# Output stage of a raw-Bass hybrid layer: how the post-norm statistics, gated copies, residual loads and result stores are scheduled

A Trainium2 kernel in raw Bass, reviewed for correctness before it was run.

## The reference

~~~python
import jax, jax.numpy as jnp
from jax import lax
import numpy as np
D_MODEL = 2048
BATCH = 1
SEQ = 128
DEPTH = 1
DEC_BATCH = 1
DEC_SEQ = 512
PAST_LEN = 128
GRID_W = 64
A_HEADS = 16
A_KV_HEADS = 4
A_GROUP = A_HEADS // A_KV_HEADS
A_HEAD_DIM = 64
A_WIDTH = A_HEADS * A_HEAD_DIM
A_KV_WIDTH = A_KV_HEADS * A_HEAD_DIM
WINDOW = 128
BLOCK = 128
ROPE_BASE = 10000.0
M_HEADS = 4
M_HEAD_DIM = 256
M_WIDTH = M_HEADS * M_HEAD_DIM
M_CHUNK = 64
EPS = 1e-6
NEG_INF = -1e30
SPLITS = (A_WIDTH, A_KV_WIDTH, A_KV_WIDTH, A_WIDTH,
          M_WIDTH, M_WIDTH, M_WIDTH, M_WIDTH, M_WIDTH, 4 * M_HEADS,
          D_MODEL, D_MODEL)
IN_WIDTH = sum(SPLITS)
kernel_name = 'hybrid_mlstm_swa_diffusion_step'
def rmsnorm(x, w):
    xf = x.astype(jnp.float32)
    y = xf * lax.rsqrt(jnp.mean(xf * xf, axis=-1, keepdims=True) + EPS)
    return (y * w.astype(jnp.float32)).astype(x.dtype)
def modulation(cvec, w_ada, b_ada):
    mod = jax.nn.silu(cvec) @ w_ada + b_ada
    shift, scale, gate = jnp.split(mod[:, None, :], 3, axis=-1)
    return shift, scale, gate
def split_proj(u, w_in):
    cuts = np.cumsum(SPLITS)[:-1].tolist()
    return jnp.split(u @ w_in, cuts, axis=-1)
def axial_rope(x):
    T = x.shape[1]
    n_rows = T // GRID_W
    rows = jnp.repeat(jnp.arange(n_rows, dtype=jnp.float32), GRID_W)
    cols = jnp.tile(jnp.arange(GRID_W, dtype=jnp.float32), n_rows)
    half = A_HEAD_DIM // 2
    nf = half // 2
    inv_freq = ROPE_BASE ** (-jnp.arange(nf, dtype=jnp.float32) / nf)
    bshape = (1, T) + (1,) * (x.ndim - 3) + (nf,)
    def rotate(xh, pos):
        ang = (pos[:, None] * inv_freq[None, :]).reshape(bshape)
        cos, sin = jnp.cos(ang), jnp.sin(ang)
        x1, x2 = xh[..., :nf], xh[..., nf:]
        return jnp.concatenate([x1 * cos - x2 * sin, x1 * sin + x2 * cos], axis=-1)
    xf = x.astype(jnp.float32)
    out = jnp.concatenate([rotate(xf[..., :half], rows), rotate(xf[..., half:], cols)], axis=-1)
    return out.astype(x.dtype)
def sink_softmax(s, sink):
    m = jnp.maximum(jnp.max(s, axis=-1, keepdims=True), sink)
    p = jnp.exp(s - m)
    return p / (jnp.sum(p, axis=-1, keepdims=True) + jnp.exp(sink - m))
def context_attention(q, k, v, sink):
    B, S = q.shape[:2]
    s = jnp.einsum('bqkgd,bskd->bkgqs', q, k).astype(jnp.float32) * (A_HEAD_DIM ** -0.5)
    sk = sink.astype(jnp.float32).reshape(1, A_KV_HEADS, A_GROUP, 1, 1)
    p = sink_softmax(s, sk).astype(v.dtype)
    o = jnp.einsum('bkgqs,bskd->bqkgd', p, v)
    return o.reshape(B, S, A_WIDTH)
def latent_attention(q, k, v, ck, cv, sink):
    B, T = q.shape[:2]
    nb = T // BLOCK
    scale = A_HEAD_DIM ** -0.5
    qb = q.reshape(B, nb, BLOCK, A_KV_HEADS, A_GROUP, A_HEAD_DIM)
    pad = ((0, 0), (BLOCK, BLOCK), (0, 0), (0, 0))
    def band(a):
        ap = jnp.pad(a, pad).reshape(B, nb + 2, BLOCK, A_KV_HEADS, A_HEAD_DIM)
        return jnp.concatenate([ap[:, :-2], ap[:, 1:-1], ap[:, 2:]], axis=2)
    kb, vb = band(k), band(v)
    qpos = jnp.arange(nb)[:, None] * BLOCK + jnp.arange(BLOCK)[None, :]
    kpos = (jnp.arange(nb)[:, None] - 1) * BLOCK + jnp.arange(3 * BLOCK)[None, :]
    kp = kpos[:, None, :]
    allowed = (jnp.abs(kp - qpos[:, :, None]) <= WINDOW) & (kp >= 0) & (kp < T)
    s_loc = jnp.einsum('bnqkgd,bnskd->bnkgqs', qb, kb).astype(jnp.float32) * scale
    s_loc = jnp.where(allowed[None, :, None, None], s_loc, NEG_INF)
    s_ctx = jnp.einsum('bnqkgd,bpkd->bnkgqp', qb, ck).astype(jnp.float32) * scale
    s = jnp.concatenate([s_loc, s_ctx], axis=-1)
    sk = sink.astype(jnp.float32).reshape(1, 1, A_KV_HEADS, A_GROUP, 1, 1)
    p = sink_softmax(s, sk).astype(v.dtype)
    nloc = 3 * BLOCK
    o = (jnp.einsum('bnkgqs,bnskd->bnqkgd', p[..., :nloc], vb)
         + jnp.einsum('bnkgqp,bpkd->bnqkgd', p[..., nloc:], cv))
    return o.reshape(B, T, A_WIDTH)
def mlstm_scan(q, k, v, log_i, log_f, C0, n0, m0):
    B, T, H, D = q.shape
    L = M_CHUNK
    nc = T // L
    def to_chunks(a):
        return jnp.moveaxis(a.reshape((B, nc, L) + a.shape[2:]), 1, 0)
    xs = tuple(to_chunks(a) for a in (q, k, v, log_i, log_f))
    tri = jnp.tril(jnp.ones((L, L), dtype=bool))
    def step(carry, inp):
        C, n, m = carry
        qc, kc, vc, ic, fc = inp
        b = jnp.cumsum(fc, axis=1)
        logD = b[:, :, None, :] - b[:, None, :, :] + ic[:, None, :, :]
        logD = jnp.where(tri[None, :, :, None], logD, -jnp.inf)
        inter = b + m[:, None, :]
        mt = jnp.maximum(inter, jnp.max(logD, axis=2))
        Dm = jnp.exp(logD - mt[:, :, None, :])
        sc = jnp.einsum('bthd,bshd->btsh', qc, kc) * Dm
        w_inter = jnp.exp(inter - mt)
        num = (jnp.einsum('btsh,bshd->bthd', sc, vc)
               + w_inter[..., None] * jnp.einsum('bthk,bhkv->bthv', qc, C))
        den = jnp.sum(sc, axis=2) + w_inter * jnp.einsum('bthk,bhk->bth', qc, n)
        h = num / jnp.maximum(jnp.abs(den), jnp.exp(-mt))[..., None]
        bL = b[:, -1, :]
        logw = bL[:, None, :] - b + ic
        m_new = jnp.maximum(bL + m, jnp.max(logw, axis=1))
        w = jnp.exp(logw - m_new[:, None, :])
        decay = jnp.exp(bL + m - m_new)
        C_new = decay[..., None, None] * C + jnp.einsum('bsh,bshk,bshv->bhkv', w, kc, vc)
        n_new = decay[..., None] * n + jnp.einsum('bsh,bshk->bhk', w, kc)
        return (C_new, n_new, m_new), h
    (C, n, m), hs = lax.scan(step, (C0, n0, m0), xs)
    h = jnp.moveaxis(hs, 0, 1).reshape(B, T, H, D)
    return h, C, n, m
def head_norm(h, w):
    B, T = h.shape[:2]
    mu = jnp.mean(h, axis=-1, keepdims=True)
    var = jnp.mean(jnp.square(h - mu), axis=-1, keepdims=True)
    y = (h - mu) * lax.rsqrt(var + EPS)
    return y.reshape(B, T, M_WIDTH) * w.astype(jnp.float32)
def mlstm_branch(mq, mk, mv, mo, mz, mg, b_gates, norm_w, C0, n0, m0):
    B, T = mq.shape[:2]
    def heads(a):
        return a.reshape(B, T, M_HEADS, M_HEAD_DIM).astype(jnp.float32)
    q, k, v = heads(mq), heads(mk) * (M_HEAD_DIM ** -0.5), heads(mv)
    g = mg.astype(jnp.float32) + b_gates.astype(jnp.float32)
    i_f, f_f, i_b, f_b = jnp.split(g, 4, axis=-1)
    C0, n0, m0 = C0.astype(jnp.float32), n0.astype(jnp.float32), m0.astype(jnp.float32)
    h_f, C_f, n_f, m_f = mlstm_scan(q, k, v, i_f, jax.nn.log_sigmoid(f_f), C0[:, 0], n0[:, 0], m0[:, 0])
    def fl(a):
        return jnp.flip(a, axis=1)
    h_b, C_b, n_b, m_b = mlstm_scan(fl(q), fl(k), fl(v), fl(i_b), fl(jax.nn.log_sigmoid(f_b)),
                                    C0[:, 1], n0[:, 1], m0[:, 1])
    h = head_norm(h_f + fl(h_b), norm_w).astype(mq.dtype)
    y = h * jax.nn.sigmoid(mo) * jax.nn.silu(mz)
    C = jnp.stack([C_f, C_b], axis=1)
    n = jnp.stack([n_f, n_b], axis=1)
    m = jnp.stack([m_f, m_b], axis=1)
    return y, C, n, m
def mixer_layer(x, shift, scale, gate, w_in, b_gates, mlstm_norm_w, attn_sink, w_proj_a, w_proj_b,
                w_out, norm_pre_w, norm_post_w, C0, n0, m0, ctx_kv):
    B, T = x.shape[:2]
    u = rmsnorm(x, norm_pre_w) * (1 + scale) + shift
    aq, ak, av, az, mq, mk, mv, mo, mz, mg, ga, gb = split_proj(u, w_in)
    q = aq.reshape(B, T, A_KV_HEADS, A_GROUP, A_HEAD_DIM)
    k = ak.reshape(B, T, A_KV_HEADS, A_HEAD_DIM)
    v = av.reshape(B, T, A_KV_HEADS, A_HEAD_DIM)
    if ctx_kv is None:
        att = context_attention(q, k, v, attn_sink)
    else:
        att = latent_attention(axial_rope(q), axial_rope(k), v, ctx_kv[0], ctx_kv[1], attn_sink)
    y_b = att * jax.nn.silu(az)
    y_a, C, n, m = mlstm_branch(mq, mk, mv, mo, mz, mg, b_gates, mlstm_norm_w, C0, n0, m0)
    merged = jax.nn.sigmoid(ga) * (y_a @ w_proj_a) + jax.nn.sigmoid(gb) * (y_b @ w_proj_b)
    out = rmsnorm(merged @ w_out, norm_post_w)
    return x + gate * out, (k, v, C, n, m)
def setup_inputs(seed: int = 0) -> dict:
    key = jax.random.key(seed)
    ks = jax.random.split(key, 20)
    f32 = jnp.float32
    def nrm(k, shape, scale=1.0):
        return jax.random.normal(k, shape, f32) * scale
    H = M_HEADS
    forget_bias = jnp.linspace(3.0, 6.0, H, dtype=f32)
    zeros_h = jnp.zeros((H,), f32)
    b_gates = nrm(ks[13], (DEPTH, 4 * H), 0.01) + jnp.concatenate([zeros_h, forget_bias, zeros_h, forget_bias])[None, :]
    return {
        'x_prompt': nrm(ks[0], (BATCH, SEQ, D_MODEL)),
        'x_sample': nrm(ks[1], (DEC_BATCH, DEC_SEQ, D_MODEL)),
        'cache_k': nrm(ks[2], (DEC_BATCH, DEPTH, PAST_LEN, A_KV_HEADS, A_HEAD_DIM)),
        'cache_v': nrm(ks[3], (DEC_BATCH, DEPTH, PAST_LEN, A_KV_HEADS, A_HEAD_DIM)),
        'state_C': nrm(ks[4], (DEC_BATCH, DEPTH, 2, M_HEADS, M_HEAD_DIM, M_HEAD_DIM), 0.1),
        'state_n': nrm(ks[5], (DEC_BATCH, DEPTH, 2, M_HEADS, M_HEAD_DIM), 0.1),
        'state_m': nrm(ks[6], (DEC_BATCH, DEPTH, 2, M_HEADS)),
        'c': nrm(ks[7], (DEC_BATCH, D_MODEL)),
        'c_ctx': nrm(ks[8], (D_MODEL,)),
        'w_ada': nrm(ks[9], (DEPTH, D_MODEL, 3 * D_MODEL), 0.5 * D_MODEL ** -0.5),
        'b_ada': nrm(ks[10], (DEPTH, 3 * D_MODEL), 0.02),
        'norm_pre_w': 1.0 + nrm(ks[11], (DEPTH, D_MODEL), 0.02),
        'norm_post_w': 1.0 + nrm(ks[12], (DEPTH, D_MODEL), 0.02),
        'w_in': nrm(ks[14], (DEPTH, D_MODEL, IN_WIDTH), D_MODEL ** -0.5),
        'b_gates': b_gates,
        'mlstm_norm_w': 1.0 + nrm(ks[15], (DEPTH, M_WIDTH), 0.02),
        'attn_sink': nrm(ks[16], (DEPTH, A_HEADS), 0.5),
        'w_proj_a': nrm(ks[17], (DEPTH, M_WIDTH, D_MODEL), M_WIDTH ** -0.5),
        'w_proj_b': nrm(ks[18], (DEPTH, A_WIDTH, D_MODEL), A_WIDTH ** -0.5),
        'w_out': nrm(ks[19], (DEPTH, D_MODEL, D_MODEL), D_MODEL ** -0.5),
    }
def reference(x_prompt, x_sample, cache_k, cache_v, state_C, state_n, state_m, c, c_ctx,
              w_ada, b_ada, norm_pre_w, norm_post_w, w_in, b_gates, mlstm_norm_w, attn_sink,
              w_proj_a, w_proj_b, w_out):
    yp, ys = x_prompt, x_sample
    Bp = x_prompt.shape[0]
    out_k, out_v, out_C, out_n, out_m = [], [], [], [], []
    for l in range(DEPTH):
        sh_p, sc_p, gt_p = modulation(c_ctx[None, :], w_ada[l], b_ada[l])
        zC = jnp.zeros((Bp, 2, M_HEADS, M_HEAD_DIM, M_HEAD_DIM), jnp.float32)
        zn = jnp.zeros((Bp, 2, M_HEADS, M_HEAD_DIM), jnp.float32)
        zm = jnp.zeros((Bp, 2, M_HEADS), jnp.float32)
        yp, (k_l, v_l, C_l, n_l, m_l) = mixer_layer(
            yp, sh_p, sc_p, gt_p, w_in[l], b_gates[l], mlstm_norm_w[l], attn_sink[l],
            w_proj_a[l], w_proj_b[l], w_out[l], norm_pre_w[l], norm_post_w[l], zC, zn, zm, None)
        out_k.append(k_l)
        out_v.append(v_l)
        out_C.append(C_l.astype(x_prompt.dtype))
        out_n.append(n_l.astype(x_prompt.dtype))
        out_m.append(m_l.astype(x_prompt.dtype))
        sh_s, sc_s, gt_s = modulation(c, w_ada[l], b_ada[l])
        ys, _ = mixer_layer(
            ys, sh_s, sc_s, gt_s, w_in[l], b_gates[l], mlstm_norm_w[l], attn_sink[l],
            w_proj_a[l], w_proj_b[l], w_out[l], norm_pre_w[l], norm_post_w[l],
            state_C[:, l], state_n[:, l], state_m[:, l], (cache_k[:, l], cache_v[:, l]))
    return (yp, ys, jnp.stack(out_k, axis=1), jnp.stack(out_v, axis=1), jnp.stack(out_C, axis=1),
            jnp.stack(out_n, axis=1), jnp.stack(out_m, axis=1))
_drawn_inputs = setup_inputs
def setup_inputs(seed=0):
    import zlib
    import numpy as np
    out = dict(_drawn_inputs(seed))
    spreads = {}
    factors = {'state_n': 4.036,
     'state_m': 2.704,
     'norm_post_w': 24.817,
     'mlstm_norm_w': 24.791,
     'attn_sink': 33.924,
     'cache_k': 5.813,
     'cache_v': 4.86}
    for name, (base, spread) in spreads.items():
        noise = np.random.default_rng([zlib.crc32(name.encode()), seed]).standard_normal(out[name].shape)
        drawn = base * np.exp(spread * noise) if base else spread * noise
        out[name] = __import__('jax').numpy.asarray(drawn.astype(out[name].dtype))
    for name, factor in factors.items():
        out[name] = (out[name] * factor).astype(out[name].dtype)
    return out
~~~

## The kernel before

This version passed the check below.

Parts that the change does not touch are left out, as marked.

~~~python
from contextlib import ExitStack
import numpy as np
import concourse.bass as bass
from concourse import mybir
F32 = mybir.dt.float32
F32R = mybir.dt.float32r
ALU = mybir.AluOpType
ACT = mybir.ActivationFunctionType
AX_X = mybir.AxisListType.X
P = 128
D = 2048
KT = D // P
LAT, CTX = 512, 128
TOK = LAT + CTX
HALF_TOK = TOK // 2
NB = LAT // P
A_HEADS, KV_HEADS, HD = 16, 4, 64
M_HEADS, MD = 4, 256
EPS = 1e-6
NEG = -1e30
SCALE = HD ** -0.5
KSCALE = MD ** -0.5
COL_M = 2560
COL_SCAN = 7680
COL_MERGE = 7696
RB_K, RB_V, RB_Z = 8, 10, 12
RB_MQ, RB_MK, RB_MV, RB_MO, RB_MZ = 20, 28, 36, 44, 52
RB_SCAN, RB_GA, RB_GB = 60, 61, 77
RB_ALL = 93
T_L0, T_L1, T_L2, T_MERGE, T_OUT, T_END = 5, 21, 69, 93, 109, 125
L1_TILES, L2_TILES = 12, 6
ADA_USES = 16
C_IDENT, C_TRIF, C_TRIB, C_PERM, C_BAND, C_COS, C_SIN, C_END = 0, 128, 256, 384, 512, 2048, 2560, 3072
# ... lines 34 to 65 left out
def hybrid_layer(nc, x_prompt, x_sample, cache_k, cache_v, state_C, state_n, state_m, c, c_ctx, w_ada, b_ada,
                 norm_pre_w, norm_post_w, w_in, b_gates, mlstm_norm_w, attn_sink, w_proj_a, w_proj_b, w_out,
                 constants, y_prompt, y_sample, new_k, new_v, new_C, new_n, new_m):
    proj = nc.dram_tensor("proj_dram", (RB_ALL * P, TOK), F32, kind="Internal").ap()
    rrow = nc.dram_tensor("rrow_dram", (2 * M_HEADS, TOK), F32, kind="Internal").ap()
    gsum = nc.dram_tensor("gsum_dram", (P, 2 * D), F32, kind="Internal").ap()
# ... lines 72 to 76 left out
    with ExitStack() as ctx:
        def sb(name, shape, dt=F32):
            return ctx.enter_context(nc.sbuf_tensor(name, shape, dt))
        def sem(name):
            return ctx.enter_context(nc.semaphore(name))
        bank = [ctx.enter_context(nc.psum_tensor(f"bank{i}", [P, 512], F32)) for i in range(8)]
        ab = bank[4:8]
        XH = sb("XH", [P, KT, TOK], F32R)
        XL = sb("XL", [P, KT, TOK], F32R)
        Y = sb("Y", [P, KT, TOK])
        RAW = sb("RAW", [P, 4, 1024])
        WH = sb("WH", [P, 2, 1024], F32R)
        WL = sb("WL", [P, 2, 1024], F32R)
        OUTS = sb("OUTS", [P, 2, TOK])
        CK = sb("CK", [P, 384])
        ROWS = sb("ROWS", [88, P])
        VC = sb("VC", [P, 88])
        MODS = sb("MODS", [P, 32, 2])
        SCL = sb("SCL", [P, KT, 2])
        ONES = sb("ONES", [P, P])
        SS = sb("SS", [P, 5])
        RSTD = sb("RSTD", [P, 5])
        COLS = sb("COLS", [P, 5, 100])
        COLH = sb("COLH", [P, 5, 4])
        M0B = sb("M0B", [P, 2, M_HEADS])
        M0H = sb("M0H", [P, 2])
        MNH = sb("MNH", [P, 2])
        ENM = sb("ENM", [P, 5, 2])
        DEN = sb("DEN", [P, 2])
        ZERO = sb("ZERO", [P, 8])
        HP = sb("HP", [P, 1])
        WORK = sb("WORK", [P, 11500])
# ... lines 109 to 117 left out
        GI, GF, GT, GB, GM = (work(TOK) for _ in range(5))
        BIAS = work(2)
        M0R = work(1)
        TA = work(TOK)
        AR = work(2048, "p (s n) -> p s n", s=2)
        SQ = AR.rearrange("p s n -> p (s n)")
        MR = work(1024, "p (u n) -> p u n", u=2)
        cursor[0] = 11500 - 2 * D
        GACC = work(2 * D, "p (v n) -> p v n", v=2)
        cursor[0] = 0
        AC = work(C_END - C_PERM)
# ... lines 129 to 131 left out
        QT = work(2 * TOK, "p (c t) -> p c t", c=2)
        ZT = work(2 * TOK, "p (c t) -> p c t", c=2)
        KK = work(1024)
        VVT = work(TOK)
        VA = work(6 * HD, "p (b d) -> p b d", b=6)
        CKG = work(2 * HD)
        KO = work(HD)
        SINK = work(4)
        PR = work(2 * 2 * 512, "p (u e s) -> p u e s", u=2, e=2)
        EZ = PR.rearrange("p u e s -> p (u e s)")[:, 0:2 * TOK]
        PT = work(2 * 512, "p (e s) -> p e s", e=2)
        OB = work(2 * HD)
        RT = work(512)
        MX = work(8)
        NM, SE, RSUM, RDEN = MX[:, 0:2], MX[:, 2:4], MX[:, 4:6], MX[:, 6:8]
        MXR = work(2)
        attention_end = cursor[0]
        cursor[0] = 0
        MQ = work(2 * TOK, "p (c t) -> p c t", c=2)
        mk_at = cursor[0]
        MK = work(2 * TOK, "p (c t) -> p c t", c=2)
        mv_at = cursor[0]
        MVT = work(2 * TOK, "p (c t) -> p c t", c=2)
        QSF = WORK[:, mk_at:mk_at + 2 * LAT].rearrange("p (c t) -> p c t", c=2)
        PF = WORK[:, mv_at:mv_at + 1280]
        VT = work(5 * 257, "p (b d) -> p b d", b=5)
        KP = work(MD)
        KW = work(2 * MD, "p (r d) -> p r d", r=2)
        CA = work(2 * 2 * 257, "p (r c d) -> p r c d", r=2, c=2)
        RB = work(2 * TOK, "p (r t) -> p r t", r=2)
        HH = RB.rearrange("p r t -> p (r t)").rearrange("p (b d) -> p b d", b=5)
        QSB = work(2 * LAT, "p (c t) -> p c t", c=2)
        PB = work(1280)
        PP = work(2 * P, "p (r t) -> p r t", r=2)
        BNS = work(30, "p (b s) -> p b s", b=5)
        MVAR = work(10, "p (b s) -> p b s", b=5)
        MRS = work(5)
        QS, PM = [QSF, QSB], [PF, PB]
        cursor[0] = 0
        GAB = work(2 * 2 * TOK, "p (u g t) -> p u g t", u=2, g=2)
        MT = work(2 * TOK, "p (g t) -> p g t", g=2)
        cursor[0] = 0
        GW = work(2 * D, "p (g n) -> p g n", g=2)
        xr_at = cursor[0]
        XR = work(3 * D, "p (u n) -> p u n", u=3)
        GS = WORK[:, xr_at:xr_at + 2 * D].rearrange("p (v n) -> p v n", v=2)
        NPW = WORK[:, xr_at + 2 * D:xr_at + 3 * D]
        SSQ = work(20, "p (b n) -> p b n", b=5)
        SQS = work(512)
        OR = Y[:, :, :].rearrange("p k t -> p (k t)").rearrange("p (b n) -> p b n", b=5)
        XT = OR
        rows_in, const_in, x_in, aconst_in = sem("rows_in"), sem("const_in"), sem("x_in"), sem("aconst_in")
        m0_in, mnull = sem("m0_in"), sem("mnull")
        raw_in = [sem(f"raw_in{i}") for i in range(4)]
        gada_in = [sem(f"gada_in{i}") for i in range(2)]
        mr_zero = sem("mr_zero")
        silu_e, silu_done, rows_t, vc_done = sem("silu_e"), sem("silu_done"), sem("rows_t"), sem("vc_done")
        ada_used, ada_row, ada_t, ada_out = sem("ada_used"), sem("ada_row"), sem("ada_t"), sem("ada_out")
        gada_used, gacc_init, gacc_stored = sem("gada_used"), sem("gacc_init"), sem("gacc_stored")
        gacc_zero, gs_in, ones_set = sem("gacc_zero"), sem("gs_in"), sem("ones_set")
        sq_done, ms_done, rstd_done, xn_done = sem("sq_done"), sem("ms_done"), sem("rstd_done"), sem("xn_done")
        scl_done, xt_psum, u_done, u_hi, u_lo = sem("scl_done"), sem("xt_psum"), sem("u_done"), sem("u_hi"), sem("u_lo")
        hi_done, lo_done, w_used = sem("hi_done"), sem("lo_done"), sem("w_used")
        out_ready = sem("out_ready")
        spilled = [sem(f"spilled{i}") for i in range(2)]
        scan_zero, scan_in, scan_t, scan_e, scan_ln, scan_rows, scan_stored = (
            sem(n) for n in ("scan_zero", "scan_in", "scan_t", "scan_e", "scan_ln", "scan_rows", "scan_stored"))
        cols_psum, cols_done = sem("cols_psum"), sem("cols_done")
        pads_zero, att_in, prep_psum, roped, kv_out, kvo_ready, ez_done = (
            sem(n) for n in ("pads_zero", "att_in", "prep_psum", "roped", "kv_out", "kvo_ready", "ez_done"))
        s_psum, neg_max, probs, probs_t, probs_t_sb, o_psum, o_ready, ot_psum, yb_done = (
            sem(n) for n in ("s_psum", "neg_max", "probs", "probs_t", "probs_t_sb", "o_psum", "o_ready", "ot_psum",
                             "yb_done"))
        ones_col, ml_in, ml_gates_in, ml_vt, ml_vt_sb, ml_s, ml_pre, ml_decay, ml_p, ml_sp, ml_pp, ml_w, ml_qs, ml_kw = (
            sem(n) for n in ("ones_col", "ml_in", "ml_gates_in", "ml_vt", "ml_vt_sb", "ml_s", "ml_pre", "ml_decay", "ml_p",
                             "ml_sp", "ml_pp", "ml_w", "ml_qs", "ml_kw"))
        ml_uf, ml_ufd, ml_ub, ml_ubd, ml_up, ml_upd, ml_cb, ml_cbd, ml_state_out = (
            sem(n) for n in ("ml_uf", "ml_ufd", "ml_ub", "ml_ubd", "ml_up", "ml_upd", "ml_cb", "ml_cbd", "ml_state_out"))
        ml_var, ml_rs, ml_h, ml_ht, ml_eg, ml_ya = (
            sem(n) for n in ("ml_var", "ml_rs", "ml_h", "ml_ht", "ml_eg", "ml_ya"))
        y_hi, y_lo, sig_in = sem("y_hi"), sem("y_lo"), [sem("sig_in0"), sem("sig_in1")]
        sig_done, merged = sem("sig_done"), sem("merged")
        m_hi, m_lo, gw_psum, gw_done = sem("m_hi"), sem("m_lo"), sem("gw_psum"), sem("gw_done")
        o_copied, o_sq, o_ms, o_root, o_y, stored = (
            sem(n) for n in ("o_copied", "o_sq", "o_ms", "o_root", "o_y", "stored"))
        xr_in = [sem(f"xr_in{i}") for i in range(3)]
        act_chain, dve_chain, pool_chain = sem("act_chain"), sem("dve_chain"), sem("pool_chain")
        block = ctx.enter_context(nc.Block())
        @block.sync
        def _(sp):
            sp.dma_start(CK[:, :], constants[:, 0:C_PERM]).then_inc(const_in, 16)
            for r0, src, n in ((0, c[0], 16), (16, c_ctx, 16), (32, norm_pre_w[0], 16), (48, b_ada[0, 0:4096], 32),
                               (80, mlstm_norm_w[0], 8)):
                sp.dma_start(ROWS[r0:r0 + n, :], src.rearrange("(r p) -> r p", p=P)).then_inc(rows_in, 16)
            def ada_chunk(ch):
                for q in range(8):
                    if not (isinstance(ch, int) and q < 4):
                        sp.wait_ge(ada_used, 8 * ch + (q - 3))
                    sp.dma_start(RAW[:, q % 4, :].rearrange("p (k n) -> p k n", k=2),
                                 w_ada_v[:, 2 * q:2 * q + 2, bass.ds(512 * ch, 512)]).then_inc(raw_in[q % 4], 16)
            ada_chunk(0)
            for b in range(5):
                src = x_sample[0, b * P:(b + 1) * P, :] if b < NB else x_prompt[0]
                sp.dma_start(XT[:, b, :], src).then_inc(x_in, 16)
            with sp.Fori(1, 8) as ch:
                ada_chunk(ch)
            def w_half(g_base, g, slot, src, k=8):
                if g_base is not None:
                    sp.wait_ge(lo_done, g_base)
                sp.dma_start(RAW[:, slot, :].rearrange("p (k n) -> p k n", k=k), src).then_inc(raw_in[slot], 16)
            def in_tile(t, i, col):
                for x in range(2):
                    g = 2 * t + x
                    slot = g % 4
                    if isinstance(i, int) and g + i < 4:
                        sp.wait_ge(ada_used, 64 + g - 3)
                        lo = None
                    else:
                        lo = 2 * i + (g - 3)
                    w_half(lo, g, slot, w_in_v[:, 8 * x:8 * x + 8, bass.ds(col, P)])
# ... lines 252 to 265 left out
            l0_body(0)
            sp.wait_ge(scan_stored, 16 * 4)
            sp.wait_ge(cols_done, 1)
            sp.dma_start(AC, constants[:, C_PERM:C_END]).then_inc(aconst_in, 16)
# ... lines 270 to 291 left out
            with sp.Fori(0, 4) as g:
                for k in range(L1_TILES):
# ... lines 294 to 297 left out
                    if k == 4:
                        sp.wait_ge(kvo_ready, g + 1)
                        sp.dma_start(new_k[0, 0, :, g, :], KO).then_inc(kv_out, 16)
                        sp.dma_start(new_v[0, 0, :, g, :], VA[:, NB, :]).then_inc(kv_out, 16)
            with sp.Fori(0, 4) as h:
                def states_out(r):
# ... lines 304 to 308 left out
                def head_loads():
# ... lines 310 to 313 left out
                    sp.wait_ge(ml_state_out, 128 * h + 16)
                    for dst, rb in ((MVT, RB_MV), (MK, RB_MK), (MQ, RB_MQ)):
                        sp.dma_start(dst, proj[bass.ds(2 * P * h + rb * P, 2 * P), :]
                                     .rearrange("(c p) t -> p c t", p=P)).then_inc(ml_in, 16)
                    for r in range(2):
# ... lines 319 to 330 left out
                states_out(0)
                sp.wait_ge(ml_cbd, h + 1)
                states_out(1)
            with sp.Fori(0, 8) as i:
                for k in range(2):
                    for x, wv in ((0, w_pa_v), (1, w_pb_v)):
                        g = 2 * (T_MERGE + k) + x
                        w_half(4 * i + (g - 3), g, g % 4, wv[:, :, bass.ds(P * k + 2 * P * i, P)])
            with sp.Fori(0, 4) as n:
                for q in range(8):
                    g = 2 * T_OUT + q
                    w_half(8 * n + (g - 3), g, g % 4, w_out_v[:, 2 * q:2 * q + 2, bass.ds(512 * n, 512)], k=2)
            sp.wait_ge(stored, 16 * 5)
            sp.wait_ge(kv_out, 16 * 8 + 16)
            sp.wait_ge(ml_state_out, 16 * 8 * M_HEADS + 16)
        @block.gpsimd
        def _(pool):
            chain = Chain(pool, pool_chain)
            nc.gpsimd.memset(HP[:, :], -0.5).then_inc(mnull, 1)
            for n, (s, used) in enumerate(((yb_done, 1), (kv_out, 16), (ml_ya, 1), (ml_state_out, 16),
                                           (merged, 1), (o_sq, 1))):
                nc.gpsimd.memset(ZERO[:, n:n + 1], 0.0).then_inc(s, used)
            nc.gpsimd.memset(MR, 0.0).then_inc(mr_zero, 1)
            pool.dma_start(M0B[:, :, :].rearrange("p r h -> p (r h)"),
                           state_m[0, 0].rearrange("r h -> (r h)").partition_broadcast(P)).then_inc(m0_in, 16)
            def spill(t, i, row):
                pool.wait_ge(out_ready, i + (t + 1))
                pool.dma_start(proj[bass.ds(row * P, P), :], OUTS[:, t % 2, :]).then_inc(spilled[t % 2], 16)
            nc.gpsimd.memset(ONES[:, :], 1.0).then_inc(ones_set, 1)
            nc.gpsimd.memset(GACC, 0.0).then_inc(gacc_zero, 1)
            pool.wait_ge(gacc_zero, 1)
            for v in range(2):
                pool.dma_start(GACC[0:1, v, :], b_ada[0:1, 4096:6144]).then_inc(gacc_init, 16)
            for a in (GI, GF, TA):
                chain.link(nc.gpsimd.memset(a[0:100, :], 0.0))
            chain.link(nc.gpsimd.memset(BIAS[0:36, :], 0.0))
            chain.link(nc.gpsimd.memset(M0R[0:36, :], 0.0))
            for r, tile, col in ((0, GI, 0), (4, GF, 1), (8, GI, 0), (12, GF, 1)):
                at = 32 * (r // 8)
                pool.dma_start(BIAS[at:at + 4, col:col + 1],
                               b_gates[0, r:r + 4].rearrange("(p o) -> p o", o=1)).then_inc(scan_in, 16)
            for r in range(2):
                pool.dma_start(M0R[32 * r:32 * r + 4, :],
                               state_m[0, 0, r].rearrange("(p o) -> p o", o=1)).then_inc(scan_in, 16)
            pool.wait_ge(mnull, 1)
            pool.wait_ge(ms_done, 1)
            nc.gpsimd.tensor_tensor(RSTD[:, :], SS[:, :], HP[:, 0:1].to_broadcast([P, 5]), ALU.pow).then_inc(rstd_done, 1)
            spill(0, 0, RB_SCAN)
            pool.wait_ge(spilled[0], 16)
            for r, tile in ((0, GI), (4, GF), (8, GI), (12, GF)):
                at = 32 * (r // 8)
                pool.dma_start(tile[at:at + 4, :], proj[RB_SCAN * P + r:RB_SCAN * P + r + 4, :]).then_inc(scan_in, 16)
            for t in range(1, T_L0):
                spill(t, 0, t - 1)
                if t == 2:
                    pool.wait_ge(scan_rows, 1)
                    for r in range(2):
                        at = 32 * r
                        end = TOK - 1 if r == 0 else LAT
                        pool.dma_start(rrow[4 * r:4 * r + 4, :], GF[at:at + 4, :]).then_inc(scan_stored, 16)
                        pool.dma_start(new_m[0, 0, r].rearrange("(p o) -> p o", o=1),
                                       GM[at:at + 4, end:end + 1]).then_inc(scan_stored, 16)
            with pool.Fori(0, 4) as ch:
                for k in range(4):
                    spill(T_L0 + k, 4 * ch, 4 * ch + (T_L0 - 1 + k))
            pool.wait_ge(gacc_stored, 16)
            pool.wait_ge(scan_stored, 16 * 4)
            pool.wait_ge(cols_done, 1)
            chain.link(nc.gpsimd.memset(KK[:, 0:P], 0.0))
            nc.gpsimd.memset(KK[:, P + LAT:2 * P + LAT], 0.0).then_inc(pads_zero, 1)
            with pool.Fori(0, KV_HEADS) as g:
                for k in range(L1_TILES):
                    row = RB_GA + k + 2 * g if k < 2 else RB_MQ + (k - 2) + 10 * g
                    spill(T_L1 + k, L1_TILES * g, row)
            pool.wait_ge(yb_done, 10 * KV_HEADS + 1)
            pool.wait_ge(kv_out, 32 * KV_HEADS + 16)
            nc.gpsimd.memset(VT[:, :, MD:MD + 1], 1.0).then_inc(ones_col, 1)
            def head_rows(rb, h):
                return proj[bass.ds(2 * P * h + rb * P, 2 * P), :].rearrange("(c p) t -> p c t", p=P)
            with pool.Fori(0, M_HEADS) as h:
                for k in range(L2_TILES):
# ... lines 412 to 417 left out
                    if k == 3:
                        pool.wait_ge(ml_var, h + 1)
                        nc.gpsimd.tensor_tensor(MRS, MVAR[:, :, 1], HP[:, 0:1].to_broadcast([P, 5]),
                                                ALU.pow).then_inc(ml_rs, 1)
            pool.wait_ge(ml_ya, M_HEADS + 1)
            pool.wait_ge(spilled[0], 16 * ((T_MERGE + 1) // 2))
# ... lines 424 to 427 left out
            merge_gates(0, 0)
            merge_gates(1, 1)
            pool.wait_ge(ml_state_out, 128 * M_HEADS + 16)
            pool.dma_start(GS.rearrange("p v n -> p (v n)"), gsum).then_inc(gs_in, 16)
            pool.dma_start(NPW, norm_post_w[0].partition_broadcast(P)).then_inc(gs_in, 16)
            with pool.Fori(1, 8) as i:
                for u in range(2):
                    pool.wait_ge(merged, 2 * i + u)
                    merge_gates(2 * i + u, u)
            pool.wait_ge(gw_done, 8)
            for b in range(5):
                if b == 3:
                    pool.wait_ge(o_ms, 1)
                    nc.gpsimd.tensor_tensor(RSTD[:, :], SS[:, :], HP[:, 0:1].to_broadcast([P, 5]),
                                            ALU.pow).then_inc(o_root, 1)
                if b >= 3:
                    pool.wait_ge(o_y, b - 2)
                src = x_sample[0, b * P:(b + 1) * P, :] if b < NB else x_prompt[0]
                pool.dma_start(XR[:, b % 3, :], src).then_inc(xr_in[b % 3], 16)
                if b == 3:
                    pool.dma_start(y_sample[0, 0:P, :], OR[:, 0, :]).then_inc(stored, 16)
            for b in range(1, 5):
                pool.wait_ge(o_y, b + 1)
                dst = y_sample[0, b * P:(b + 1) * P, :] if b < NB else y_prompt[0]
                pool.dma_start(dst, OR[:, b, :]).then_inc(stored, 16)
        @block.scalar
        def _(act):
            def hi(i, per, gs):
                slot = gs % 4
                act.wait_ge(raw_in[slot], 4 * per * i + 16 * (ADA_USES + gs // 4 + 1))
                if not (isinstance(i, int) and gs < 2):
                    act.wait_ge(w_used, per * i + (gs - 1))
                nc.scalar.activation(WH[:, gs % 2, :], RAW[:, slot, :], ACT.Copy).then_inc(hi_done, 1)
            def evac(i, t):
                act.wait_ge(w_used, 2 * i + (2 * t + 2))
                if not (isinstance(i, int) and t + i < 2):
                    act.wait_ge(spilled[t % 2], 8 * i + 16 * (t // 2))
# ... lines 465 to 475 left out
            for b in range(5):
                act.wait_ge(x_in, 16 * 5)
                if b:
                    act.wait_ge(sq_done, b)
                nc.scalar.activation(SQ, XT[:, b, :], ACT.Square, accum_out=SS[:, b:b + 1]).then_inc(sq_done, 1)
            act.wait_ge(scl_done, 1)
            for k in range(KT):
# ... lines 483 to 489 left out
                if k == 8:
                    hi(0, 0, 0)
            act.wait_ge(u_lo, KT)
            hi(0, 0, 1)
            for t in range(1, T_L0):
                hi(0, 0, 2 * t)
                evac(0, t - 1)
                hi(0, 0, 2 * t + 1)
                if t == 2:
                    act.wait_ge(scan_t, 1)
                    nc.scalar.activation(GB[0:36, :], GB[0:36, :], ACT.Exp).then_inc(scan_e, 1)
                    act.wait_ge(scan_e, 1)
                    nc.scalar.activation(GB[0:36, :], GB[0:36, :], ACT.Ln, bias=1.0).then_inc(scan_ln, 1)
            with act.Fori(0, 4) as ch:
                for k in range(4):
# ... lines 505 to 540 left out
            with act.Fori(0, M_HEADS) as h:
                chain.enter(h, 4)
                def decays():
                    act.wait_ge(ml_pre, h + 1)
                    for r in range(2):
                        for i in range(NB):
# ... lines 547 to 549 left out
                            if off[2] > off[1]:
                                nc.scalar.activation(PM[r][:, off[0]:off[0] + off[2] - off[1]], RB[:, r, off[1]:off[2]],
                                                     ACT.Exp, bias=COLH[:, i, r:r + 1])
                        ins = nc.scalar.activation(PP[:, r, :], PP[:, r, :], ACT.Exp, bias=COLH[:, NB, r:r + 1])
                    ins.then_inc(ml_decay, 1)
                def inter():
# ... lines 556 to 559 left out
                for s in range(2 * L2_TILES):
                    t, x = divmod(s, 2)
                    hi(h, 2 * L2_TILES, 2 * T_L2 + s)
                    if x == 0:
                        evac(L2_TILES * h, T_L2 + t - 1)
# ... lines 565 to 572 left out
                chain.leave(M_HEADS)
            hi(0, 0, 2 * T_MERGE)
            evac(0, T_MERGE - 1)
            act.wait_ge(ml_ya, M_HEADS + 1)
            act.wait_ge(w_used, 2 * T_MERGE)
            for k in range(KT):
                nc.scalar.activation(XH[:, k, :], Y[:, k, :], ACT.Copy).then_inc(y_hi, 1)
            def sigmoids(i, u):
                act.wait_ge(sig_in[u], 32 * i + 32)
                nc.scalar.activation(GAB[:, u, :, :], GAB[:, u, :, :], ACT.Sigmoid).then_inc(sig_done, 1)
            with act.Fori(0, 8) as i:
                for u in range(2):
                    hi(i, 4, 2 * (T_MERGE + u) + 1)
                    sigmoids(i, u)
                    hi(i, 4, 2 * (T_MERGE + u) + 2)
            act.wait_ge(merged, 16 + 1)
            for k in range(KT):
                nc.scalar.activation(XH[:, k, :], Y[:, k, :], ACT.Copy).then_inc(m_hi, 1)
            act.wait_ge(m_lo, KT)
            def out_squares(n, nst):
                for b in range(5):
                    act.wait_ge(o_copied, 5 * n + (5 * nst + b + 1))
                    if nst or b or not isinstance(n, int):
                        act.wait_ge(o_sq, 5 * n + (5 * nst + b) + 1)
                    nc.scalar.activation(SQS, bank[b][:, :], ACT.Square,
                                         accum_out=SSQ[:, b, bass.ds(n + nst, 1)]).then_inc(o_sq, 1)
            for q in range(8):
                hi(0, 0, 2 * T_OUT + 1 + q)
            with act.Fori(0, 2) as n:
                for q in range(8):
                    hi(n, 8, 2 * T_OUT + 9 + q)
                    if q == 0:
                        out_squares(n, 0)
            for q in range(7):
                hi(0, 0, 2 * T_OUT + 25 + q)
                if q == 0:
                    out_squares(0, 2)
            out_squares(0, 3)
        @block.vector
        def _(dve):
            chain = Chain(dve, dve_chain)
            V = nc.vector
            def lo(i, per, gs):
                dve.wait_ge(hi_done, per * i + (gs + 1))
                V.tensor_tensor(WL[:, gs % 2, :], RAW[:, gs % 4, :], WH[:, gs % 2, :].bitcast(F32),
                                ALU.subtract).then_inc(lo_done, 1)
            dve.wait_ge(silu_e, 1)
            V.tensor_tensor(ROWS[0:32, :], ROWS[0:32, :], OUTS[0:32, 0, 0:P], ALU.mult).then_inc(silu_done, 1)
            dve.wait_ge(rows_t, 1)
            V.tensor_copy(VC[:, :], bank[7][:, 0:88]).then_inc(vc_done, 1)
            dve.wait_ge(sq_done, 5)
            V.tensor_scalar(SS[:, :], SS[:, :], 1.0 / D, EPS, ALU.mult, ALU.add).then_inc(ms_done, 1)
            dve.wait_ge(rstd_done, 1)
            for b in range(5):
                V.tensor_scalar(XT[:, b, :], XT[:, b, :], RSTD[:, b:b + 1], None, ALU.mult).then_inc(xn_done, 1)
            def mod_row(i, u):
                dve.wait_ge(ada_used, 16 * i + 8 * (u + 1))
# ... lines 630 to 658 left out
            for t in range(1, T_L0):
                for x in range(2):
                    lo(0, 0, 2 * t + x)
                if t == 2:
                    R = slice(0, 36)
                    dve.wait_ge(scan_in, 16 * 10)
                    dve.wait_ge(pool_chain, 5)
                    chain.link(V.tensor_scalar(GI[R, :], GI[R, :], BIAS[R, 0:1], None, ALU.add))
                    chain.link(V.tensor_scalar(GT[R, :], GF[R, :], BIAS[R, 1:2], None, ALU.add))
                    V.scalar_tensor_tensor(GB[R, :], GT[R, :], -1.0, GT[R, :], ALU.mult, ALU.min).then_inc(scan_t, 1)
                    dve.wait_ge(scan_ln, 1)
                    chain.link(V.scalar_tensor_tensor(GT[R, :], GT[R, :], 0.0, GB[R, :], ALU.min, ALU.subtract))
                    for r in range(2):
# ... lines 672 to 677 left out
                    for r in range(2):
# ... lines 679 to 681 left out
                        ins = V.tensor_tensor(GF[at, :], GB[at, :], GM[at, :], ALU.subtract)
                    ins.then_inc(scan_rows, 1)
                if t == 4:
                    dve.wait_ge(cols_psum, 1)
# ... lines 686 to 901 left out
            def merge(i, u):
                dve.wait_ge(merged, 2 * i + u + 1)
                dve.wait_ge(w_used, 4 * i + (2 * (T_MERGE + u) + 2))
                dve.wait_ge(sig_done, 2 * i + (u + 1))
                for gi in range(2):
# ... lines 907 to 922 left out
            dve.wait_ge(m_lo, KT)
            def out_copy(n, nst):
                dve.wait_ge(w_used, 8 * n + (2 * T_OUT + 8 * nst + 8))
                for b in range(5):
                    cs = bass.ds(512 * n + 512 * nst, 512)
                    V.tensor_tensor(OR[:, b, cs], bank[b][:, :], GW[:, b // NB, cs], ALU.mult).then_inc(o_copied, 1)
            def gate_rows(j):
                dve.wait_ge(gw_psum, j + 1)
# ... lines 931 to 933 left out
            for q in range(8):
                lo(0, 0, 2 * T_OUT + 1 + q)
                gate_rows(q)
            dve.wait_ge(gw_done, 8)
            with dve.Fori(0, 2) as n:
                out_copy(n, 0)
                for q in range(8):
                    lo(n, 8, 2 * T_OUT + 9 + q)
            out_copy(0, 2)
            for q in range(7):
                lo(0, 0, 2 * T_OUT + 25 + q)
            out_copy(0, 3)
            dve.wait_ge(o_sq, 20 + 1)
            chain.link(V.tensor_reduce(SS[:, :], SSQ, AX_X, ALU.add))
            V.tensor_scalar(SS[:, :], SS[:, :], 1.0 / D, EPS, ALU.mult, ALU.add).then_inc(o_ms, 1)
            dve.wait_ge(o_root, 1)
            dve.wait_ge(o_copied, 20)
            for b in range(5):
                dve.wait_ge(xr_in[b % 3], 16 * (b // 3 + 1))
                V.scalar_tensor_tensor(OR[:, b, :], OR[:, b, :], RSTD[:, b:b + 1], XR[:, b % 3, :],
                                       ALU.mult, ALU.add).then_inc(o_y, 1)
        @block.tensor
        def _(pe):
            def transpose(out, in_, k=P):
                return pe.transpose(out, in_, ident[0:k, 0:k])
            pe.wait_ge(const_in, 16)
            pe.wait_ge(rows_in, 16 * 5)
            pe.wait_ge(silu_done, 1)
            transpose(bank[7][:, 0:88], ROWS[:, :], 88).then_inc(rows_t, 1)
            pe.wait_ge(vc_done, 1)
            def mod_columns(i, c, first):
                pe.wait_ge(ada_row, 2 * i + (c + 1))
# ... lines 966 to 970 left out
            def mod_chunk(i, u, first):
                if not first:
                    pe.wait_ge(ada_row, 2 * i + (u - 1))
                for q in range(8):
                    pe.wait_ge(raw_in[q % 4], 64 * i + 16 * (2 * u + q // 4 + 1))
                    wv = RAW[:, q % 4, :].rearrange("p (k n) -> p k n", k=2)
                    for k in range(2):
                        kt = 2 * q + k
# ... lines 979 to 990 left out
            for k in range(KT):
                if k >= 2:
                    pe.wait_ge(u_done, k - 1)
                for b in range(5):
                    out = bank[2 * (k % 2)][:, b * P:(b + 1) * P] if b < NB else bank[2 * (k % 2) + 1][:, 0:P]
                    ins = transpose(out, XT[:, b, k * P:(k + 1) * P])
                ins.then_inc(xt_psum, 1)
# ... lines 998 to 1010 left out
            def half(i2, i, t, x, k_wait=None):
                if x == 0 and not (isinstance(i, int) and t + i < 2):
                    pe.wait_ge(out_ready, i + (t - 1))
                pe.wait_ge(lo_done, i2 + (2 * t + x + 1))
                ins = product(bank[2 * (t % 2):2 * (t % 2) + 2], x, 8 * x, 8, x == 0, x == 1, k_wait)
                ins.then_inc(w_used, 1)
            for x in range(2):
                half(0, 0, 0, x, u_lo)
            for t in range(1, T_L0):
                for x in range(2):
                    if t == 4 and x == 0:
                        pe.wait_ge(scan_rows, 1)
                        for b in range(5):
                            ins = transpose(ab[0][:, 100 * b:100 * b + 100], TA[0:100, b * P:(b + 1) * P], 100)
# ... lines 1025 to 1101 left out
            with pe.Fori(0, M_HEADS) as h:
# ... lines 1103 to 1132 left out
                for s in range(2 * L2_TILES):
# ... lines 1134 to 1150 left out
                    if s == 7:
                        pe.wait_ge(ml_ubd, h + 1)
                        for r in range(2):
                            pe.matmul(ab[r][:, 0:257], PP[:, r, :], VT[:, NB, :], start=True, stop=True)
                        state(0).then_inc(ml_up, 1)
                    if s == 8:
                        pe.wait_ge(ml_upd, h + 1)
                        state(1).then_inc(ml_cb, 1)
                    if s == 10:
                        pe.wait_ge(ml_h, h + 1)
                        for cc in range(2):
                            for b in range(5):
                                out = ab[cc][:, b * P:(b + 1) * P] if b < NB else ab[2][:, cc * P:(cc + 1) * P]
                                ins = transpose(out, HH[:, b, cc * P:(cc + 1) * P])
                        ins.then_inc(ml_ht, 1)
# ... lines 1166 to 1169 left out
            def merge_tile(i, u, k_wait):
                if k_wait is None:
                    pe.wait_ge(merged, 2 * i + u)
                for x in range(2):
                    pe.wait_ge(lo_done, 4 * i + (2 * (T_MERGE + u) + x + 1))
                    b0 = 4 * u + 2 * x
                    product(bank[b0:b0 + 2], x, 8 * x, 8, True, True, k_wait).then_inc(w_used, 1)
            for u in range(2):
                merge_tile(0, u, y_lo)
# ... lines 1179 to 1182 left out
            pe.wait_ge(ones_set, 1)
            pe.wait_ge(gs_in, 32)
            def out_half(i8, q, k_wait, copied):
                pe.wait_ge(lo_done, i8 + (2 * T_OUT + q + 1))
                wh = WH[:, q % 2, :].rearrange("p (k n) -> p k n", k=2)
                wl = WL[:, q % 2, :].rearrange("p (k n) -> p k n", k=2)
                for k in range(2):
                    kt = 2 * q + k
                    if k_wait:
                        pe.wait_ge(m_lo, kt + 1)
                    for b in range(5):
                        if kt == 0 and copied is not None:
                            pe.wait_ge(o_sq, copied + b + 1)
                        toks = slice(b * P, (b + 1) * P)
                        for wi, (x, w) in enumerate(((XH, wh), (XH, wl), (XL, wh))):
                            ins = pe.matmul(bank[b][:, :], x[:, kt, toks], w[:, k, :],
                                            start=(kt == 0 and wi == 0), stop=(kt == KT - 1 and wi == 2))
                ins.then_inc(w_used, 1)
            for q in range(8):
                out_half(0, q, True, None)
                if q >= 2:
                    pe.wait_ge(gw_done, q - 1)
                pe.matmul(bank[5 + q % 2][:, :], ONES[:, :], GS[:, q // 4, 512 * (q % 4):512 * (q % 4) + 512],
                          start=True, stop=True).then_inc(gw_psum, 1)
            with pe.Fori(0, 3) as n:
                for q in range(8):
                    out_half(8 * n + 8, q, False, 5 * n + 1)
PER_GATE = 8
PER_KV = 1 + 5 + 10 * 3
PER_HEAD = 10 * 4 + 2 + 2 + 2
# ... lines 1213 to 1216 left out
_INS = ['x_prompt', 'x_sample', 'cache_k', 'cache_v', 'state_C', 'state_n', 'state_m', 'c', 'c_ctx', 'w_ada', 'b_ada',
        'norm_pre_w', 'norm_post_w', 'w_in', 'b_gates', 'mlstm_norm_w', 'attn_sink', 'w_proj_a', 'w_proj_b', 'w_out']
_OUTS = [(1, 128, 2048), (1, 512, 2048), (1, 1, 128, 4, 64), (1, 1, 128, 4, 64), (1, 1, 2, 4, 256, 256),
         (1, 1, 2, 4, 256), (1, 1, 2, 4)]
def kernel(**inputs):
# ... lines 1222 to 1225 left out
    for name in _INS:
        a = np.ascontiguousarray(inputs[name])
        arrays[f"in_{name}_dram"] = a
        args.append(nc.dram_tensor(f"in_{name}_dram", a.shape, mybir.dt.from_np(a.dtype), kind="ExternalInput").ap())
    arrays["constants_dram"] = shape_constants()
    args.append(nc.dram_tensor("constants_dram", (P, C_END), F32, kind="ExternalInput").ap())
    for i, shape in enumerate(_OUTS):
        args.append(nc.dram_tensor(f"out_{i}_dram", shape, F32, kind="ExternalOutput").ap())
# ... lines 1234 to 1237 left out
~~~

## The change

The change shortens the tail of the kernel, where `merged @ w_out` is normalised, gated and added to the residual. The sum-of-squares pass on the Scalar engine starts as soon as a 512-column output group is complete, beside the Vector engine's gated copy, and the Tensor engine waits for both before it reuses a bank. All five residual blocks are prefetched, the last two into the weight staging buffer once it is free. The result stores move from the Pool queue to the SP queue.

~~~diff
--- before.py
+++ after.py
@@ -173,8 +173,10 @@
         cursor[0] = 0
         GW = work(2 * D, "p (g n) -> p g n", g=2)
         xr_at = cursor[0]
         XR = work(3 * D, "p (u n) -> p u n", u=3)
+        XRB = [XR[:, b, :] if b < 3 else RAW[:, 2 * (b - 3):2 * (b - 3) + 2, :].rearrange("p s n -> p (s n)")
+               for b in range(5)]
         GS = WORK[:, xr_at:xr_at + 2 * D].rearrange("p (v n) -> p v n", v=2)
         NPW = WORK[:, xr_at + 2 * D:xr_at + 3 * D]
         SSQ = work(20, "p (b n) -> p b n", b=5)
         SQS = work(512)
@@ -193,10 +195,10 @@
         scl_done, xt_psum, u_done, u_hi, u_lo = sem("scl_done"), sem("xt_psum"), sem("u_done"), sem("u_hi"), sem("u_lo")
         hi_done, lo_done, w_used = sem("hi_done"), sem("lo_done"), sem("w_used")
         out_ready = sem("out_ready")
         spilled = [sem(f"spilled{i}") for i in range(2)]
-        scan_zero, scan_in, scan_t, scan_e, scan_ln, scan_rows, scan_stored = (
-            sem(n) for n in ("scan_zero", "scan_in", "scan_t", "scan_e", "scan_ln", "scan_rows", "scan_stored"))
+        scan_in, scan_t, scan_e, scan_ln, scan_rows, scan_stored = (
+            sem(n) for n in ("scan_in", "scan_t", "scan_e", "scan_ln", "scan_rows", "scan_stored"))
         cols_psum, cols_done = sem("cols_psum"), sem("cols_done")
         pads_zero, att_in, prep_psum, roped, kv_out, kvo_ready, ez_done = (
             sem(n) for n in ("pads_zero", "att_in", "prep_psum", "roped", "kv_out", "kvo_ready", "ez_done"))
         s_psum, neg_max, probs, probs_t, probs_t_sb, o_psum, o_ready, ot_psum, yb_done = (
@@ -213,9 +215,9 @@
         sig_done, merged = sem("sig_done"), sem("merged")
         m_hi, m_lo, gw_psum, gw_done = sem("m_hi"), sem("m_lo"), sem("gw_psum"), sem("gw_done")
         o_copied, o_sq, o_ms, o_root, o_y, stored = (
             sem(n) for n in ("o_copied", "o_sq", "o_ms", "o_root", "o_y", "stored"))
-        xr_in = [sem(f"xr_in{i}") for i in range(3)]
+        xr_in = [sem(f"xr_in{i}") for i in range(5)]
         act_chain, dve_chain, pool_chain = sem("act_chain"), sem("dve_chain"), sem("pool_chain")
         block = ctx.enter_context(nc.Block())
         @block.sync
         def _(sp):
@@ -339,8 +341,12 @@
             with sp.Fori(0, 4) as n:
                 for q in range(8):
                     g = 2 * T_OUT + q
                     w_half(8 * n + (g - 3), g, g % 4, w_out_v[:, 2 * q:2 * q + 2, bass.ds(512 * n, 512)], k=2)
+            for b in range(5):
+                sp.wait_ge(o_y, b + 1)
+                dst = y_sample[0, b * P:(b + 1) * P, :] if b < NB else y_prompt[0]
+                sp.dma_start(dst, OR[:, b, :]).then_inc(stored, 16)
             sp.wait_ge(stored, 16 * 5)
             sp.wait_ge(kv_out, 16 * 8 + 16)
             sp.wait_ge(ml_state_out, 16 * 8 * M_HEADS + 16)
         @block.gpsimd
@@ -436,21 +442,13 @@
                     merge_gates(2 * i + u, u)
             pool.wait_ge(gw_done, 8)
             for b in range(5):
                 if b == 3:
-                    pool.wait_ge(o_ms, 1)
-                    nc.gpsimd.tensor_tensor(RSTD[:, :], SS[:, :], HP[:, 0:1].to_broadcast([P, 5]),
-                                            ALU.pow).then_inc(o_root, 1)
-                if b >= 3:
-                    pool.wait_ge(o_y, b - 2)
+                    pool.wait_ge(lo_done, 2 * T_END)
                 src = x_sample[0, b * P:(b + 1) * P, :] if b < NB else x_prompt[0]
-                pool.dma_start(XR[:, b % 3, :], src).then_inc(xr_in[b % 3], 16)
-                if b == 3:
-                    pool.dma_start(y_sample[0, 0:P, :], OR[:, 0, :]).then_inc(stored, 16)
-            for b in range(1, 5):
-                pool.wait_ge(o_y, b + 1)
-                dst = y_sample[0, b * P:(b + 1) * P, :] if b < NB else y_prompt[0]
-                pool.dma_start(dst, OR[:, b, :]).then_inc(stored, 16)
+                pool.dma_start(XRB[b], src).then_inc(xr_in[b], 16)
+            pool.wait_ge(o_ms, 1)
+            nc.gpsimd.tensor_tensor(RSTD[:, :], SS[:, :], HP[:, 0:1].to_broadcast([P, 5]), ALU.pow).then_inc(o_root, 1)
         @block.scalar
         def _(act):
             def hi(i, per, gs):
                 slot = gs % 4
@@ -589,25 +587,25 @@
             for k in range(KT):
                 nc.scalar.activation(XH[:, k, :], Y[:, k, :], ACT.Copy).then_inc(m_hi, 1)
             act.wait_ge(m_lo, KT)
             def out_squares(n, nst):
+                act.wait_ge(w_used, 8 * n + (2 * T_OUT + 8 * nst + 8))
                 for b in range(5):
-                    act.wait_ge(o_copied, 5 * n + (5 * nst + b + 1))
                     if nst or b or not isinstance(n, int):
                         act.wait_ge(o_sq, 5 * n + (5 * nst + b) + 1)
                     nc.scalar.activation(SQS, bank[b][:, :], ACT.Square,
                                          accum_out=SSQ[:, b, bass.ds(n + nst, 1)]).then_inc(o_sq, 1)
             for q in range(8):
                 hi(0, 0, 2 * T_OUT + 1 + q)
             with act.Fori(0, 2) as n:
                 for q in range(8):
-                    hi(n, 8, 2 * T_OUT + 9 + q)
                     if q == 0:
                         out_squares(n, 0)
+                    hi(n, 8, 2 * T_OUT + 9 + q)
             for q in range(7):
-                hi(0, 0, 2 * T_OUT + 25 + q)
                 if q == 0:
                     out_squares(0, 2)
+                hi(0, 0, 2 * T_OUT + 25 + q)
             out_squares(0, 3)
         @block.vector
         def _(dve):
             chain = Chain(dve, dve_chain)
@@ -948,10 +946,10 @@
             V.tensor_scalar(SS[:, :], SS[:, :], 1.0 / D, EPS, ALU.mult, ALU.add).then_inc(o_ms, 1)
             dve.wait_ge(o_root, 1)
             dve.wait_ge(o_copied, 20)
             for b in range(5):
-                dve.wait_ge(xr_in[b % 3], 16 * (b // 3 + 1))
-                V.scalar_tensor_tensor(OR[:, b, :], OR[:, b, :], RSTD[:, b:b + 1], XR[:, b % 3, :],
+                dve.wait_ge(xr_in[b], 16)
+                V.scalar_tensor_tensor(OR[:, b, :], OR[:, b, :], RSTD[:, b:b + 1], XRB[b],
                                        ALU.mult, ALU.add).then_inc(o_y, 1)
         @block.tensor
         def _(pe):
             def transpose(out, in_, k=P):
@@ -1191,8 +1189,9 @@
                     if k_wait:
                         pe.wait_ge(m_lo, kt + 1)
                     for b in range(5):
                         if kt == 0 and copied is not None:
+                            pe.wait_ge(o_copied, copied + b)
                             pe.wait_ge(o_sq, copied + b + 1)
                         toks = slice(b * P, (b + 1) * P)
                         for wi, (x, w) in enumerate(((XH, wh), (XH, wl), (XL, wh))):
                             ins = pe.matmul(bank[b][:, :], x[:, kt, toks], w[:, k, :],
~~~

## The check

The check is the build for the chip, then a run in the instruction-level simulator with its race detector on. The run must end, and the outputs must be finite and agree with the reference within bounds. The ways it can end:

A. it passes
B. a data race: two accesses to the same memory (SBUF, PSUM or DRAM) that nothing orders, a PSUM bank conflict among them
C. a semaphore race: a wait that different increments can meet, or an increment or clear that is not ordered with a wait and can change what the wait sees
D. deadlock or hang: instructions wait on each other for ever, whether the build finds the cycle, the simulator stops, or the run times out
E. NaN or inf turns up in an output or on the way
F. wrong values: finite, but they differ from the reference by more than the check allows
G. a read of memory that was never written or still holds another tile's data, or an access out of bounds
H. the build refuses the kernel: no space, an operand or instruction that the hardware rules do not allow, or a check of the builder such as low-precision accumulation
I. the chip stops the program with an error

## The review, before the run

**PSUM banks 0 to 4, the place that deserves the least trust.** PE writes them in `out_half`. DVE reads them in `out_copy`, and ACT reads them in `out_squares`.

Before the change, ACT waited per bank with `act.wait_ge(o_copied, 5 * n + (5 * nst + b + 1))`, so its read of bank b followed DVE's read of bank b. That line is gone.

ACT now waits once, with `act.wait_ge(w_used, 8 * n + (2 * T_OUT + 8 * nst + 8))`. DVE's `out_copy` waits for the same value. For the first group both need `w_used` of 226; for the later groups they need 234, 242 and 250. Both then walk `bank[b][:, :]` over all 128 partitions and 512 columns, in the order b = 0 to 4.

No semaphore joins the two engines inside a group. ACT's `o_sq` wait refers to its own earlier squares (plus the initial Pool increment). DVE waits on nothing from ACT until `dve.wait_ge(o_sq, 20 + 1)`.

In group 0 DVE starts slightly later, because `gate_rows(7)` and `gw_done` come first. That is timing, not ordering. In groups 1 to 3 both engines are released by the same increment on bank 0.

Both accesses are reads, so no data hazard exists in the usual sense. PSUM is stricter: the Trainium skill's PSUM page says that two different engines touching the same bank and quadrant at once collide, ScalarE reads against VectorE reads included, and that colliding reads mostly return wrong data. A detector that models this must report an unordered ACT/DVE pair here. The remaining doubt is whether it counts two reads.

**Bank reuse by PE.** In pass n+1, bank b waits for `o_copied >= 5n+1+b` and `o_sq >= 5n+b+2`. `o_sq` starts at 1 from the Pool memset, so both values mean that bank b of pass n has been read by both engines. The added `o_copied` wait is necessary and exact. Safe.

**ACT reordering.** `out_squares` now precedes the group's first `hi`. Before group 0's squares, splits up to gs 226 have been issued, and PE needs only 218 to 225 to reach `w_used` 226. The squares do not depend on the split that follows. No cycle.

**RAW reused for residual blocks 3 and 4.** Pool waits `lo_done >= 2 * T_END` = 250. The last `lo` is gs = 218+31 = 249, so 250 is reached exactly. Each `lo` waits for its `hi_done`, and each `hi` for its `raw_in`, so the loads and both engines' reads are finished. PE reads RAW only in the modulation phase. Slots 0:2 and 2:4, flattened, give 2048 fp32 each. Safe.

**XR slots 0 to 2.** They alias GS and NPW. `pool.wait_ge(gw_done, 8)` still guards them. Safe.

**`xr_in`.** There are five semaphores, one DMA and one wait of 16 on each. No mixed increments.

**`o_ms` and `o_root`.** Pool issues the loads first and then waits for `o_ms`. DVE reaches `o_ms` without needing the loads. No deadlock.

**Stores on SP.** SP waits `o_y >= b+1` for each block, after its weight loads are issued. Five stores raise `stored` to 80, which is the final wait. DVE does not write OR[:, b, :] again.

**SQS and SSQ.** They overlap PB and PP from the mLSTM phase. ACT has since passed `ml_ya`, `merged` 17 and `m_lo` 16, so the lost `o_copied` edge does not expose them. SQS rewrites stay chained through `o_sq`.

**Removed `scan_zero`.** No visible line uses it. The pool zeroing goes through `pool_chain`. The semaphore total is about 119, below the 256 on the core, of which some are reserved.

**Numerics.** The same squares, gate product and reciprocal root are computed. Nothing new is uninitialised.

Every suspicion closes on a line except the shared read of banks 0 to 4. A safe form would keep the per-bank `o_copied` wait, or stagger the two engines with an explicit edge per bank.

Chances: A 0.35, B 0.57, C 0.02, D 0.02, E 0.01, F 0.01, G 0.01, H 0.005, I 0.005.

Forecast: B.

## The result

The version failed with a data race.

~~~text
PsumBankConflict: PSUM bank conflict (core 0): DVE READ(bank0) and the earlier Activation READ(bank0) both use PSUM bank 0, partitions 0-31, and nothing orders them: the earlier instruction is Activation instruction #814 and engine DVE is only synchronized with Activation instructions through #813. Two engines may not access one 2048-byte PSUM bank within the same 32-partition quadrant at the same time, reads included and whether or not their bytes overlap (here partitions 0-127 on Activation and 0-127 on DVE): the bank is one single-ported RAM per partition and the hardware does not arbitrate. On trn2 the NEFF runs to completion and NRT reports TRAINIUM_NC_ERROR_TYPE_PSUM_COLLISION (NRT_EXEC_COMPLETED_WITH_ERR, code 1004), a colliding read can return corrupted data and a colliding Activation or DVE write is mostly dropped; measured for every pairing of a PE write, an Activation read or write and a DVE read or write in one block, clean across quadrants and across banks. Order the two with a semaphore wait, or put them on different banks. (neuron-cc's scheduler fences such pairs, in a pass concourse does not run; Tile serializes the accesses to each PSUM bank.)
Prior Instruction I-2246 : ACT Activation out=[dt.float32@WORK_set+10260:[[11500, 128], [1, 512]], dt.float32@WORK_set:R[Activation_tmp_2244][[11500, 128], [1, 1]]] in=[dt.float32@bank0_set:[[512, 128], [1, 512]], 0, 1, 0] func=ActivationFunctionType.Square  update:S[o_sq]++1
Current Instruction I-3763 : DVE TensorTensor out=[dt.float32@Y_set:R[DVE_tmp_3770][[10240, 128], [1, 512]]] in=[dt.float32@bank0_set:[[512, 128], [1, 512]], dt.float32@WORK_set:R[DVE_tmp_3768][[11500, 128], [1, 512]]] op=AluOpType.mult  update:S[o_copied]++1
~~~

## The repair

A later version passed the same check. Against the failing version:

~~~diff
--- before.py
+++ after.py
@@ -582,20 +582,20 @@
                 for u in range(2):
                     hi(i, 4, 2 * (T_MERGE + u) + 1)
                     sigmoids(i, u)
                     hi(i, 4, 2 * (T_MERGE + u) + 2)
             act.wait_ge(merged, 16 + 1)
             for k in range(KT):
                 nc.scalar.activation(XH[:, k, :], Y[:, k, :], ACT.Copy).then_inc(m_hi, 1)
             act.wait_ge(m_lo, KT)
             def out_squares(n, nst):
-                act.wait_ge(w_used, 8 * n + (2 * T_OUT + 8 * nst + 8))
                 for b in range(5):
+                    act.wait_ge(o_copied, 5 * n + (5 * nst + b + 1))
                     if nst or b or not isinstance(n, int):
                         act.wait_ge(o_sq, 5 * n + (5 * nst + b) + 1)
                     nc.scalar.activation(SQS, bank[b][:, :], ACT.Square,
                                          accum_out=SSQ[:, b, bass.ds(n + nst, 1)]).then_inc(o_sq, 1)
             for q in range(8):
                 hi(0, 0, 2 * T_OUT + 1 + q)
             with act.Fori(0, 2) as n:
                 for q in range(8):
                     if q == 0:
@@ -1184,19 +1184,18 @@
                 pe.wait_ge(lo_done, i8 + (2 * T_OUT + q + 1))
                 wh = WH[:, q % 2, :].rearrange("p (k n) -> p k n", k=2)
                 wl = WL[:, q % 2, :].rearrange("p (k n) -> p k n", k=2)
                 for k in range(2):
                     kt = 2 * q + k
                     if k_wait:
                         pe.wait_ge(m_lo, kt + 1)
                     for b in range(5):
                         if kt == 0 and copied is not None:
-                            pe.wait_ge(o_copied, copied + b)
                             pe.wait_ge(o_sq, copied + b + 1)
                         toks = slice(b * P, (b + 1) * P)
                         for wi, (x, w) in enumerate(((XH, wh), (XH, wl), (XL, wh))):
                             ins = pe.matmul(bank[b][:, :], x[:, kt, toks], w[:, k, :],
                                             start=(kt == 0 and wi == 0), stop=(kt == KT - 1 and wi == 2))
                 ins.then_inc(w_used, 1)
             for q in range(8):
                 out_half(0, q, True, None)
                 if q >= 2:
~~~

## Which parts matter

Each of these was run through the same check:

- only the part of the repair at lines 591 to 593 (from `act.wait_ge(w_used, 8 * n + (2 * T_OUT + 8 * nst + 8))`) of the failing version: passed the check
- only the part of the repair at lines 1193 to 1193 (from `pe.wait_ge(o_copied, copied + b)`) of the failing version: failed with a data race ("PsumBankConflict: PSUM bank conflict (core 0): DVE READ(bank0) and the earlier PE WRITE(bank0) both use PSUM bank 0, partitions 0-31, and nothing orders them: the earlier instruction is PE instruction #11961 and engine DVE is only synchronized with PE instructions through #11958. Two engines may not access one 2048-byte PSUM bank within the same 32-partition quadrant at the same time, reads included and whether or not their bytes overlap (here partitions 0-127 on PE and 0-127 on DVE): the bank is one single-ported RAM per partition and the hardware does ")

## Why

**The fault.** Two engines read the five output banks, and the change removed the edge that ordered those reads within a group.

DVE reads each bank in `V.tensor_tensor(OR[:, b, cs], bank[b][:, :], GW[:, b // NB, cs], ALU.mult).then_inc(o_copied, 1)`. ACT reads the same bank in `nc.scalar.activation(SQS, bank[b][:, :], ACT.Square, ...)`. Before the change ACT waited per bank with `act.wait_ge(o_copied, 5 * n + (5 * nst + b + 1))`, so its read of bank b came after DVE's.

The change replaced that with one wait, `act.wait_ge(w_used, 8 * n + (2 * T_OUT + 8 * nst + 8))`. `out_copy` waits for the same value: 226 for the first group, then 234, 242 and 250. It proves that PE has finished the group, but says nothing about the other reader. Both engines then start at bank 0, over all 128 partitions.

**How the message comes about.** Both instructions in the message address through registers (`R[Activation_tmp_2244]`, `R[DVE_tmp_3770]`). That fits `out_squares(n, 0)` and `out_copy(n, 0)` inside the two `Fori(0, 2)` loops.

In code order, ACT's last instruction before a group's first square is a weight split: gs 226 before trip 0, gs 234 before trip 1. DVE's last `lo` before its copies waits for that split through `hi_done`. DVE therefore knows ACT up to the split and not the square after it, which agrees with "only synchronized with Activation instructions through #813" against "#814". Reading #813 as the split is an inference from code order.

**What the repair does.** The change at lines 591 to 593 drops the `w_used` wait and restores the `o_copied` wait. Alone, it passed. It is a cure: ACT now reads bank b only after DVE's read of it has completed. The finished matmuls are still guaranteed, because DVE waited for `w_used` before raising `o_copied`. ACT may still read one bank while DVE reads the next, since that is a different bank.

The other half, removing `pe.wait_ge(o_copied, copied + b)`, cures nothing. Alone, it failed with "DVE READ(bank0) and the earlier PE WRITE(bank0)". In the failing version `o_sq` no longer implies `o_copied`, so this wait is what stops PE from overwriting a bank that DVE has not copied. Once ACT waits for `o_copied` again, `o_sq` implies DVE's read too. The PE wait is then redundant, and removing it is a clean-up.

The rest of the change stays in the repaired version, which passed: residual blocks in `XRB`, five `xr_in` semaphores, result stores on SP, the Pool power after the loads, `out_squares` ahead of `hi`, and the removed `scan_zero`. None of it causes the failure.

**Not settled.** The message does not say which loop trip raised it. Groups 2 and 3 have the same unordered pair by the code, but the printed message does not show them.

## On a chip

Yes, if the two reads overlap in time: the Trainium skill's PSUM page records a ScalarE read against a VectorE read of one bank and quadrant as a measured collision, with status 1004 and mostly wrong data for the colliding readers. From the second group on, the code releases both engines on the same `w_used` value with bank 0 first (in the first group DVE also waits for `gw_psum` and `gw_done`), so overlap is likely, but no chip run of this kernel is shown.

## The review in hindsight

The review was right in cause, place and letter. The deciding step was comparing the two waits, "DVE's `out_copy` waits for the same value", and then applying the PSUM rule to two reads instead of stopping at "no data hazard exists in the usual sense". Its suggested safe form, keeping the per-bank `o_copied` wait, is the part of the repair that passed alone. Its finding that PE's added `o_copied` wait was necessary is confirmed by the run that removed only that line.

One sentence is wrong as written: "DVE waits on nothing from ACT until `dve.wait_ge(o_sq, 20 + 1)`." Each `lo` on DVE waits for `hi_done`, which ACT raises. The conclusion survives because the last split DVE has waited for before a group's copies precedes that group's squares in ACT's order. Following those waits would have given a frontier that agrees with the message, if #813 is that split.

The 0.35 left on a pass rested on doubt whether the detector counts two reads. The message answers that with "reads included".

## What to carry to other kernels

When a wait on a sibling reader is swapped for a wait on the shared producer, check whether both readers touch the same PSUM bank and quadrant: two reads from different engines need an edge as much as a write and a read do. Giving the readers separate waits can also break implied orderings downstream, so check that the next writer of the bank then waits for both. When such a chain is put back and the writer still waits for the last reader in it, the extra wait at the writer becomes redundant, as it did here; remove it only together with the restored chain, because here its removal alone failed with a PE write against a DVE read.
